# A change to a kernel

A Trainium2 kernel in raw Bass. Each change is traced through the code before it is run; then its result is given, and at the end why.

## The inputs

From the reference program:

~~~python
D_MODEL = 1024
BATCH = 1
SEQ = 512
DEPTH = 2
GRID_W = 64
CTX_LEN = 256
N_BRANCH = 3
MIX_W = 512
HEAD_DIM = 64
N_HEADS = MIX_W // HEAD_DIM
CONV_WIDTH = 3
D_DECAY_LORA = 64
D_AAA_LORA = 64
D_GATE_LORA = 128
NA_ROWS = 8
NA_COLS = 16
D_FF = -(-(8 * D_MODEL) // (3 * 256)) * 256
ROPE_THETA = 10000.0
EPS = 1e-6
LN_X_EPS = 64e-5
NEG_INF = -1e30
C_CONV = 3 * MIX_W
C_RWKV = 3 * MIX_W + D_DECAY_LORA + D_AAA_LORA
C_ATTN = 3 * MIX_W
C_GATE = N_BRANCH * D_MODEL
D_IN = C_CONV + C_RWKV + D_GATE_LORA + C_ATTN + C_GATE
IN_SPLITS = [C_CONV, C_CONV + C_RWKV, C_CONV + C_RWKV + D_GATE_LORA, C_CONV + C_RWKV + D_GATE_LORA + C_ATTN]
RWKV_SPLITS = [MIX_W, 2 * MIX_W, 3 * MIX_W, 3 * MIX_W + D_DECAY_LORA]
kernel_name = 'hybrid_conv_rwkv7_natten_dit'
_drawn_inputs = setup_inputs
def setup_inputs(seed: int = 0) -> dict:
    key = jax.random.key(seed)
    ks = jax.random.split(key, 26)
    f32 = jnp.float32
    def nrm(k, shape, s):
        return s * jax.random.normal(k, shape, f32)
    return {
        'x': nrm(ks[0], (BATCH, SEQ, D_MODEL), 1.0),
        'c': nrm(ks[1], (BATCH, D_MODEL), 1.0),
        'ctx': nrm(ks[2], (BATCH, CTX_LEN, D_MODEL), 1.0),
        'c_ctx': nrm(ks[3], (D_MODEL,), 1.0),
        'w_ada': nrm(ks[4], (DEPTH, D_MODEL, 6 * D_MODEL), D_MODEL ** -0.5),
        'b_ada': nrm(ks[5], (DEPTH, 6 * D_MODEL), 0.01),
        'norm_g': 1.0 + nrm(ks[6], (DEPTH, 4, D_MODEL), 0.05),
        'w_in': nrm(ks[7], (DEPTH, D_MODEL, D_IN), D_MODEL ** -0.5),
        'conv_w': nrm(ks[8], (DEPTH, CONV_WIDTH, MIX_W), CONV_WIDTH ** -0.5),
        'rwkv_mu': jax.random.uniform(ks[9], (DEPTH, 2, C_RWKV), f32, 0.0, 1.0),
        'rwkv_w0': jax.random.uniform(ks[10], (DEPTH, 2, MIX_W), f32, -6.0, 0.0),
        'rwkv_w2': nrm(ks[11], (DEPTH, 2, D_DECAY_LORA, MIX_W), 0.1 * D_DECAY_LORA ** -0.5),
        'rwkv_a0': nrm(ks[12], (DEPTH, 2, MIX_W), 0.1),
        'rwkv_a2': nrm(ks[13], (DEPTH, 2, D_AAA_LORA, MIX_W), 0.5 * D_AAA_LORA ** -0.5),
        'rwkv_kk': 0.85 + nrm(ks[14], (DEPTH, MIX_W), 0.05),
        'rwkv_ka': 1.0 + nrm(ks[15], (DEPTH, MIX_W), 0.05),
        'rwkv_rk': nrm(ks[16], (DEPTH, N_HEADS, HEAD_DIM), 0.1),
        'rwkv_g2': nrm(ks[17], (DEPTH, D_GATE_LORA, MIX_W), D_GATE_LORA ** -0.5),
        'lnx_g': 1.0 + nrm(ks[18], (DEPTH, MIX_W), 0.05),
        'lnx_b': nrm(ks[19], (DEPTH, MIX_W), 0.01),
        'na_rpb': nrm(ks[20], (DEPTH, N_HEADS, 2 * NA_ROWS - 1, 2 * NA_COLS - 1), 0.1),
        'w_up': nrm(ks[21], (DEPTH, N_BRANCH, MIX_W, D_MODEL), MIX_W ** -0.5),
        'w_o': nrm(ks[22], (DEPTH, D_MODEL, D_MODEL), D_MODEL ** -0.5),
        'w_ffn_in': nrm(ks[23], (DEPTH, D_MODEL, 2 * D_FF), D_MODEL ** -0.5),
        'w_ffn_out': nrm(ks[24], (DEPTH, D_FF, D_MODEL), D_FF ** -0.5),
    }
def setup_inputs(seed=0):
    import zlib
    import numpy as np
    out = dict(_drawn_inputs(seed))
    spreads = {}
    factors = {'rwkv_w2': 8.0, 'rwkv_a0': 5.367, 'lnx_g': 6.225, 'lnx_b': 46.086, 'na_rpb': 24.054}
    for name, (base, spread) in spreads.items():
        noise = np.random.default_rng([zlib.crc32(name.encode()), seed]).standard_normal(out[name].shape)
        drawn = base * np.exp(spread * noise) if base else spread * noise
        out[name] = __import__('jax').numpy.asarray(drawn.astype(out[name].dtype))
    for name, factor in factors.items():
        out[name] = (out[name] * factor).astype(out[name].dtype)
    return out
~~~

## The kernel

This version passes the check below. Parts that the changes do not touch are left out, as marked.

~~~python
import math
from contextlib import ExitStack
import numpy as np
import concourse.bass as bass
from concourse import mybir
D, SEQ, CTX, DEPTH, MIX, HD, FF = 1024, 512, 256, 2, 512, 64, 2816
P = 128
T = CTX + SEQ
GW, GR = 64, SEQ // 64
NROW, NCOL = 8, 16
KD, KM, NJ = D // P, MIX // P, FF // P
HP = MIX // P
CHUNK = 64
NBLK = T // P
SEGS = [(0, CTX), (CTX, T)]
DSEG = [[(0, CTX), (CTX, T)], [(SEQ, T), (0, SEQ)]]
QCOLS = 16
# ... lines 18 to 30 left out
GROUP = 16
# ... lines 32 to 46 left out
    first = [upper, lower, upper, upper]
# ... lines 48 to 68 left out
    def __init__(self, sem, passes=1, per=1, primed=0):
        self.sem, self.passes, self.per, self.primed = sem, passes, per, primed
        self.total = primed + passes * per
    def ready(self, use, i, k=1):
        return i * self.per + (use * self.total + self.primed + k)
    def free(self, use, i, k=1):
        return i * self.per + (use * self.total + k)
def program(nc, a, debug=None):
# ... lines 77 to 82 left out
    with ctx:
# ... lines 84 to 89 left out
        IDENT, MEAN_D, SAME, PERM = [glob[:, j * P:(j + 1) * P] for j in range(4)]
# ... lines 91 to 97 left out
        one = sb("one", 4)
# ... lines 99 to 116 left out
        banks = ctx.enter_context(nc.psum_tensor("banks", [P, 8 * 512], F))
        bank = [banks[:, i * 512:(i + 1) * 512] for i in range(8)]
# ... lines 119 to 130 left out
        BR = arena[:, 0:3 * HP * T].rearrange("p (n k t) -> p n k t", n=3, k=HP)
# ... lines 132 to 186 left out
        before, sofar = {}, [0] * 4
# ... lines 188 to 197 left out
        def products(outs, blocks, rhs, segs, done_before=None):
# ... lines 199 to 212 left out
        WIN_HI = [win_hi[:, s * 8 * P:(s + 1) * 8 * P] for s in range(3)]
        slab_split = [sem(f"slab_split_{s}") for s in range(2)]
        def hx_product(out, high, low, k, s):
            c0, c1 = SEGS[s]
            w = slice(k * P, (k + 1) * P)
            return split_products(out, high[:, w], low[:, w], MIX_HI[:, k, c0:c1], MIX_LO[:, k, c0:c1], k == 0, k == KD - 1)
        def hx_products(outs, slot, segs, done_before=None):
            for s in segs:
                for k in range(KD):
                    first, last = hx_product(outs[s], WIN_HI[slot], slots_r[slot], k, s)
# ... lines 223 to 226 left out
        def pair(i, width=(CTX, SEQ)):
            return [bank[i][:, 0:width[0]], bank[i + 1][:, 0:width[1]]]
# ... lines 229 to 232 left out
            def tile(name, l, j):
                return a[name][l, bass.ds(j, 1), :, :]
# ... lines 235 to 297 left out
        def ada_rows(slab, out, row=0):
            left = 2 * (GROUP - 1 - row)
# ... lines 300 to 366 left out
        def square(act, use, k, src, dst, reuse=True):
# ... lines 368 to 386 left out
        def stats_pe(pe, use, segs, tiles=range(KD)):
# ... lines 388 to 466 left out
        ZSEG = [(1, 1 + CTX), (2 + CTX, 2 + T)]
        def conv_step(dve, l, i, j):
            def tile(k, s):
                return CT[:, k, SEGS[s][0]:SEGS[s][1]]
# ... lines 471 to 495 left out
        LD = rw(2 * T).rearrange("p (d t) -> p d t", d=2)
        SG = rw(T)
        A_, V_, B_, K_, R_ = (0, 1), (3, 2), (4, 7), (5, 6), (8, 9)
# ... lines 499 to 503 left out
        TSEG = [(0, CTX), (CTX + 1, W1)]
        ZR_AT = rw.at
        ZR = [rw(T + 3) for _ in range(3)]
        WIDE_AT = rw.at
        wide = rw(10 * W1)
        TMP = [wide[:, i * W1:(i + 1) * W1] for i in range(8)]
        E2, E3 = [wide[:, i * W1:(i + 1) * W1] for i in (8, 9)]
        SMALL = rw(3 * P)
# ... lines 512 to 525 left out
        SPILL = [rw(T) for _ in range(3)]
# ... lines 527 to 533 left out
        def bonus(hq):
            return BR[:, 1, bass.ds(hq, 1), :].rearrange("p a t -> p (a t)")
        PRO, BODY, TAIL, ATT = "pro", "body", "tail", "attention"
        TILES_IN = {PRO: 11, BODY: 9, TAIL: 6, ATT: 4}
        FIRST_TILE = {(PRO, -1): 0}
# ... lines 539 to 543 left out
        NRW = FIRST_TILE[ATT, 0]
# ... lines 545 to 554 left out
        def tile_segs(l, g):
            kind, i = tile_kind(g)
            return [1] if l and (kind == "gate" or (kind == "side" and i % 6 < 4) or (kind == "head" and i == 1)) else [0, 1]
        def tile_bank(l, g, s):
            if len(tile_segs(l, g)) == 2:
                return s
            return 1 - sum(len(tile_segs(l, y)) == 1 for y in range(g)) % 2
# ... lines 562 to 568 left out
        def spill_no(g):
            first = NRW if g >= NRW else 0
            return sum(tile_kind(y)[0] != "head" for y in range(first, g))
        def rows_of(l, g):
            count = lambda st, t: {PRO: t >= 8, BODY: 1 + (t % 3 == 2), TAIL: 1 + t % 2, ATT: 2}[st]
# ... lines 574 to 579 left out
        class Filler:
            def __init__(self, steps):
                self.steps, self.spent = steps, 0.0
            def upto(self, share):
                while self.spent < share:
                    more = next(self.steps, None)
                    if more is None:
                        return
                    self.spent += more
        PERIOD, LAG, NB = 15, 8, HP * NBLK
        LEAD, LIVE = 15, 17
        def start_of(k):
            return PERIOD * (k // 2) + LAG * (k % 2)
        VISITS = {PRO: LEAD, BODY: NBLK // 2 * PERIOD}
        VISITS[TAIL] = start_of(NB - 1) + LIVE - LEAD - (HP - 1) * VISITS[BODY]
        FREE, AFTER = {PRO: 70, BODY: 0, TAIL: 0}, {PRO: 0, BODY: 0, TAIL: 14}
        LAST_OF_HEAD = start_of(NBLK - 1) + LIVE - 1 - LEAD
# ... lines 597 to 605 left out
        class Thread:
            def __init__(self, steps):
                self.steps = steps
                self.gap = next(steps, 1000)
            def upto(self, gap):
                while self.gap <= gap:
                    self.gap = next(self.steps, 1000)
# ... lines 613 to 624 left out
        small_free = Count(sem("small_weights_used"), HP + 1)
        pre_prod = Count(sem("prep_products"), HP, 2 * 8)
        pre_act = Count(sem("prep_activations"), HP, 2 * 8)
        pre_dve = Count(sem("prep_vector"), HP, 2 * 8)
# ... lines 629 to 637 left out
        rows_full = [sem(f"ada_rows_loaded_{b}") for b in range(2)]
        rows_used = [sem(f"ada_rows_multiplied_{b}") for b in range(2)]
        ada_taken = sem("block_ada_rows_taken")
# ... lines 641 to 652 stand in the diff
        def tile_steps(pe, l, g, segs, banks_of, mark, rows_due):
            slot = g % 3
            for s in segs:
                for k in range(KD):
# ... lines 657 to 659 left out
                    first, last = hx_product(tile_out(l, g, s), weights_high(g), slots_r[slot], k, s)
                    if banks_of.slot_before is not None:
                        first.then_inc(slab_used[banks_of.slot_before], 1)
                        banks_of.slot_before = None
                    if k == KD - 1:
# ... lines 665 to 670 stand in the diff
        def group_columns():
            return nc.tensor.matmul(bank[6][:, CTX:CTX + 2 * GROUP], BROW, pick[:, :], start=True, stop=True)
        def rows_pe(pe, c, banks_of):
            banks_of.free(0)
# ... lines 675 to 677 left out
            ada_rows(ROWS[c % 2], bank[6][:, 0:P], c % GROUP).then_inc(rows_used[c % 2], 1)
# ... lines 679 to 681 left out
        def rows_dve(dve, c):
            dve.wait_ge(rows_used[c % 2], c // 2 + 1)
            if c % GROUP == 0:
                if c:
                    group_bias(c // GROUP - 1)
                nc.vector.tensor_copy(BROW, bank[6][:, 0:P]).then_inc(ada_taken, 1)
            else:
                dve.drain()
                nc.vector.tensor_tensor(BROW, BROW, bank[6][:, 0:P], ALU.add).then_inc(ada_taken, 1)
# ... lines 691 to 700 left out
        def tile_round(act, l, g):
            wait_slab(act, l, "rwkv", g % 3, 0, g // 3)
            nc.scalar.activation(weights_high(g), slots[g % 3][:, :], ACT.Copy).then_inc(w_high.sem, 1)
        def tile_rest(pool, l, g):
            pool.wait_ge(w_high.sem, w_high.ready(l, g))
            for half in (slice(0, 4 * P), slice(4 * P, 8 * P)):
                last = nc.gpsimd.tensor_tensor(slots_r[g % 3][:, half], slots[g % 3][:, half], weights_high(g)[:, half], ALU.subtract)
# ... lines 708 to 714 stand in the diff
            lag = 1 if l else 3
            for k in range(KD + lag):
                if k < KD:
                    wait_normed(pe, 2 * l, k)
                    for x, segs in ((0, [0, 1]), (1, segs_of(l))):
                        if k == 0:
                            pe.wait_ge(slab_split[x], l + 1)
                        for s in segs:
                            _, last = hx_product(pair(2 * x)[s], LORA_HI[x], slots_r[LORA_SLOT[x]], k, s)
# ... lines 724 to 727 left out
                if k >= lag:
                    for s in tile_order(0):
                        _, last = hx_product(tile_out(l, 0, s), weights_high(0), slots_r[0], k - lag, s)
# ... lines 731 to 734 left out
        def lora_round(act, l, s):
            wait_slab(act, l, "lora", LORA_SLOT[s], 0, 0)
            nc.scalar.activation(LORA_HI[s], slots[LORA_SLOT[s]][:, :], ACT.Copy).then_inc(lora_high, 1)
# ... lines 738 to 747 left out
        def lora_act_(act, l):
# ... lines 749 to 756 left out
            for s in tile_order(0):
                act.wait_ge(seg_prod[s], seg_count(l, 0, s))
                nc.scalar.activation(ZR[0][:, ZSEG[s][0]:ZSEG[s][1]], tile_out(l, 0, s), ACT.Copy).then_inc(seg_taken[s], 1)
# ... lines 760 to 763 left out
        def lora_dve(dve, l):
# ... lines 765 to 771 left out
            for d in range(2):
# ... lines 773 to 777 left out
                for s in range(2):
                    (z0, z1), (c0, c1) = ZSEG[s], SEGS[s]
                    last = nc.vector.scalar_tensor_tensor(out=LD[:, d, c0:c1], in0=LD[:, d, c0:c1], scalar=vec[:, V_MUL + d:V_MUL + d + 1], in1=ZL[:, z0:z1],
                                                          op0=ALU.mult, op1=ALU.add)
                last.then_inc(lora_mix, 1)
            nc.vector.tensor_scalar(OMKA, vec[:, V_KA:V_KA + HP], -1.0, 1.0, ALU.mult, ALU.add)
# ... lines 784 to 791 stand in the diff
            at_bank = Banks(pe)
            g0 = FIRST_TILE[st, hp]
            where = [0]
            def mark(name):
                gap_of[l, st, hp, name] = where[0]
# ... lines 797 to 807 stand in the diff
                def rows_due(k):
                    for c in rows_of(l, g)[(k == 6):(k == 6) + 1] if k in (3, 6) else []:
                        rows_pe(pe, c, at_bank)
                        mark(("rows", c))
                        yield 0.5
                yield from tile_steps(pe, l, g, segs, at_bank, mark, rows_due)
                if part in (None, tile_order(g)[1]):
                    at_bank.slot_before = g % 3
            def decay_and_rate(d):
                if d == 0 and st == PRO:
# ... lines 818 to 919 stand in the diff
            elif st == BODY:
                free, busy = 0, weight(0, 9) + prep + read
            else:
# ... lines 923 to 937 stand in the diff
        def stage_act(act, l, st, hp, hq, chain):
            g0, nt = FIRST_TILE[st, hp], TILES_IN[st]
            at = lambda name: gap_of[l, st, hp, name]
            outs = [1, 0] if l == 0 else [1]
# ... lines 942 to 948 stand in the diff
                    kind, i = tile_kind(g)
                    segs = [s for s in tile_order(g) if s in tile_segs(l, g)]
                    y, b = spill_no(g), spill_no(g) % 3
                    for s in segs:
                        yield at((g, s))
                        if s == segs[0] and kind == "head" and g >= HEAD_AT[1]:
                            act.wait_ge(pre_dve.sem, pre_dve.ready(l, hq, 14))
                        if s == segs[0] and kind != "head" and (l or y >= 3):
                            act.wait_ge(spilled[b].sem, spilled[b].ready(l, y // 3 - 1, 16))
                        act.wait_ge(seg_prod[s], seg_count(l, g, s))
                        dst = ZR[i][:, ZSEG[s][0]:ZSEG[s][1]] if kind == "head" else SPILL[b][:, SEGS[s][0]:SEGS[s][1]]
                        nc.scalar.activation(dst, tile_out(l, g, s), ACT.Copy).then_inc(seg_taken[s], 1)
                    if kind != "head":
                        yield at((g, segs[-1])) + 1
                        act.wait_ge(seg_taken[segs[-1]], seg_count(l, g, segs[-1]))
                        lo = SEGS[min(segs)][0]
                        act.dma_start(tile_at(g)[:, lo:T], SPILL[b][:, lo:T]).then_inc(spilled[b].sem, 16)
# ... lines 966 to 987 stand in the diff
                    act.drain()
                    nc.scalar.activation(TMP[4], TMP[4], ACT.Exp, scale=-DECAY).then_inc(pre_act.sem, 1)
                    act.drain()
                    for (c0, c1), (k0, k1) in zip(TSEG, ((0, 4), (4, 12))):
# ... lines 992 to 1019 stand in the diff
            for i in range(FREE[st]):
                between(i)
            for v in range(VISITS[st]):
# ... lines 1023 to 1027 left out
        def stage_dve(dve, l, st, hp, hq, chain):
            g0 = FIRST_TILE[st, hp]
            at = lambda name: gap_of[l, st, hp, name]
            outs = [1, 0] if l == 0 else [1]
            both_done, lo, tlo = 2 // len(outs), SEGS[outs[-1]][0], TSEG[outs[-1]][0]
# ... lines 1033 to 1037 left out
            def preparation():
                mu = lambda d, o: vec[:, bass.ds(hq + (V_MU + (d * 3 + o) * HP), 1)]
                g, pace = -0.5, 0 if st == PRO else 0.5
# ... lines 1041 to 1053 left out
                    dve.drain()
                def mixed(o, d, out):
                    c = tlo if o == 0 else 0
# ... lines 1057 to 1063 stand in the diff
                    before_writing(1, d)
                    mix(1, d, TMP[1])
                    g += pace
# ... lines 1067 to 1071 left out
                    nc.vector.tensor_scalar(TMP[7], TMP[1], vec[:, bass.ds(hq + V_KK, 1)], None, ALU.mult).then_inc(pre_dve.sem, 1)
                    if d:
# ... lines 1074 to 1081 left out
                        g += pace
                        yield g
                        mix(2, d, TMP[2])
# ... lines 1085 to 1091 stand in the diff
                        sl = slice(None) if d == 0 else slice(None, None, -1)
                        nc.vector.tensor_tensor_scan(TMP[4][:, t0:t1][:, sl], KEEP[:, c0:c1], TMP[3][:, t0:t1][:, sl], 0.0, ALU.mult, ALU.add)
                    dve.drain()
                    g += pace
                    yield g
# ... lines 1097 to 1114 stand in the diff
                        before_writing(2, d)
                        mix(0, d, TMP[0])
                        g += pace
# ... lines 1118 to 1121 left out
                    dve.wait_ge(pre_act.sem, pre_act.ready(l, hq, k + 4))
# ... lines 1123 to 1128 left out
                    nc.vector.tensor_tensor(TMP[1], TMP[1], TMP[3], ALU.mult).then_inc(pre_dve.sem, 1)
                    g += pace
                    yield g
                    dve.wait_ge(pre_act.sem, pre_act.ready(l, hq, k + 8))
# ... lines 1133 to 1139 stand in the diff
                        g += pace
                        yield g
                        mixed(2, d, TMP[2]).then_inc(made.sem, 1)
                    g += pace
                    yield g
                    nc.vector.scalar_tensor_tensor(out=TMP[6][:, tlo:], in0=TMP[0][:, tlo:], scalar=vec[:, bass.ds(hq + V_RK, 1)], in1=TMP[1][:, tlo:], op0=ALU.mult, op1=ALU.mult)\
                      .then_inc(pre_dve.sem, 1)
                    g += pace
                    yield g
# ... lines 1149 to 1162 stand in the diff
                    g += pace
                    yield g
                    nc.vector.scalar_tensor_tensor(out=E3, in0=TMP[7], scalar=-1.0, in1=E3, op0=ALU.mult, op1=ALU.mult).then_inc(made.sem, 1)
# ... lines 1166 to 1171 left out
                    nc.vector.tensor_tensor(TMP[5], TMP[5], E2, ALU.mult).then_inc(made.sem, 1)
# ... lines 1173 to 1175 left out
            def readout():
                ready = hq if st == BODY else hp
                yield LAST_OF_HEAD if st == BODY else VISITS[TAIL] - 1
# ... lines 1179 to 1192 stand in the diff
                dve.drain()
                yield g + 0.5
                nc.vector.tensor_scalar(TMP[1][:, lo:T], TMP[1][:, lo:T], vec[:, bass.ds(hp + V_LG, 1)], vec[:, bass.ds(hp + V_LB, 1)], ALU.mult, ALU.add)
                dve.drain()
                yield g + 1
                nc.vector.tensor_tensor(TMP[1][:, lo:T], TMP[1][:, lo:T], bonus(hp)[:, lo:T], ALU.add)
                dve.drain()
                yield g + 1.5
                nc.vector.tensor_tensor(bonus(hp)[:, lo:T], TMP[1][:, lo:T], TMP[4][:, lo:T], ALU.mult).then_inc(post_dve.sem, 1)
            threads = ([Thread(preparation())] if st != TAIL else []) + ([Thread(readout())] if st != PRO else []) + [Thread(rows())]
# ... lines 1203 to 1214 left out
        def stage_sp(sp, l, st, hp, hq):
            stage = 0 if st == PRO else hp + 1
            def small_load(first):
                if not first:
                    sp.wait_ge(small_free.sem, small_free.ready(l, stage))
                j = 0 if first else stage + 1
                sp.dma_start(SMALL, a["w_small"][l, bass.ds(j, 1), :, :].rearrange("a p n -> p (a n)")).then_inc(small_full, 16)
            def store(o, d):
                src = (TMP[2], TMP[1], TMP[0], E3, TMP[5])[o]
                place = (V_, K_, R_, A_, B_)[o][d]
                sp.wait_ge(made.sem, made.ready(l, hq, 5 * d + o + 1))
                for s, (n0, n1) in enumerate(((0, 2), (2, NBLK))):
                    dst = ddx_dram[bass.ds(hq * (2 * NBLK) + 2 * n0, 2 * (n1 - n0)), :, place, :].rearrange("c p t -> p c t")
                    x = src[:, TSEG[s][0]:TSEG[s][1]].rearrange("p (c t) -> p c t", t=CHUNK)
                    sp.dma_start(dst, x if d == 0 else x[:, ::-1, :]).then_inc(stored[o].sem, 16)
# ... lines 1230 to 1247 left out
            g0 = FIRST_TILE[st, hp]
# ... lines 1249 to 1301 left out
            else:
                for t in range(6):
                    if t < 3:
                        stage_load(hp, t + 3)
                    if t == 2:
                        sp.wait_ge(post_dve.sem, post_dve.ready(l, hp - 1, 4))
# ... lines 1308 to 1327 left out
        def gram_banks(s, j):
            A, B, C, D = HOME[s]
# ... lines 1330 to 1332 left out
        def block_pe(pe, l, k):
            s, i, n = k % 2, k // 2, k % NBLK
            outputs = outputs_of(l, n)
            A, B, C, D = [bank[b] for b in HOME[s]]
# ... lines 1337 to 1452 left out
        def block_act(act, l, k):
            s, i, n, hp = k % 2, k // 2, k % NBLK, k // NBLK
            outputs = outputs_of(l, n)
            A, B, C, D = [bank[b] for b in HOME[s]]
# ... lines 1457 to 1499 left out
        def block_dve(dve, l, k):
            s, i, n = k % 2, k // 2, k % NBLK
            A, B, C, D = HOME[s]
# ... lines 1503 to 1568 left out
        def rwkv_pool(pool, l):
            tail = FIRST_TILE[TAIL, HP - 1]
            for g in range(2, NRW + 2):
                if g == tail + 3:
                    pool.wait_ge(made.sem, made.ready(l, HP - 1, 10))
                    for y in range(NT):
                        kind, i = tile_kind(y)
                        if kind == "side" and 3 <= i < 6:
                            done = spilled[spill_no(y) % 3]
# ... lines 1578 to 1585 left out
        at = Carve(WS0)
# ... lines 1587 to 1593 left out
        SM = [at(8) for _ in range(2)]
        assert at.at <= ZR_AT
        at = Carve(ZR_AT)
# ... lines 1597 to 1599 left out
        at = Carve(WIDE_AT + 5 * W1)
# ... lines 1601 to 1610 left out
        at = Carve(NJ * T + 2 * KD * T + 2 * 8 * P)
# ... lines 1612 to 1614 left out
        at = Carve(SPILL_ATT_AT)
# ... lines 1616 to 1649 left out
        def q_of(j0, hp, s=1):
# ... lines 1651 to 1657 left out
            def mark(name):
                gap_of[l, ATT, 0, name] = where[0]
# ... lines 1660 to 1665 left out
            def steps():
                for g in range(NRW, NT):
                    rows_left.extend(rows_of(l, g))
                    yield from tile_steps(pe, l, g, [s for s in (1, 0) if s in tile_segs(l, g)], at_bank, mark, rows_due)
                    at_bank.slot_before = g % 3
# ... lines 1671 to 1742 left out
        SCALE = HD ** -0.5
        def attn_act(act, l):
            at = lambda name: gap_of[l, ATT, 0, name]
            def rounding():
                for g in range(NRW + 2, NT):
                    yield at((g - 2, min(tile_segs(l, g))))
                    if g == NRW + 3:
                        rwkv_spilled(act, l)
                    tile_round(act, l, g)
            def eviction():
                for g in range(NRW, NT):
                    segs = [s for s in (1, 0) if s in tile_segs(l, g)]
                    y, b = spill_no(g), spill_no(g) % 2
                    for s in segs:
                        yield at((g, s))
                        if s == 1 and (l or y >= 2):
                            act.wait_ge(att_spilled[b].sem, att_spilled[b].ready(l, y // 2 - 1, 16))
                        act.wait_ge(seg_prod[s], seg_count(l, g, s))
                        nc.scalar.activation(SPILL_ATT[b][:, SEGS[s][0]:SEGS[s][1]], tile_out(l, g, s), ACT.Copy).then_inc(seg_taken[s], 1)
                    yield at((g, segs[-1])) + 1
                    act.wait_ge(seg_taken[segs[-1]], seg_count(l, g, segs[-1]))
                    lo = SEGS[min(segs)][0]
                    act.dma_start(tile_at(g)[:, lo:T], SPILL_ATT[b][:, lo:T]).then_inc(att_spilled[b].sem, 16)
# ... lines 1766 to 2454 left out
        cv, rk, lo, lg, qt, gt = win[0:12], win[12:24], win[24:25], win[25:26], win[26:38], win[38:62]
# ... lines 2456 to 2464 left out
        small = []
# ... lines 2466 to 2506 left out
~~~

## The check

Each version is built for the chip and then run in the instruction-level simulator with its race detector on. The run must end, and the outputs must be finite and agree with the reference within bounds. A version can fail by a data race, a semaphore race, a deadlock, NaN or inf, wrong values, a read of memory that it has not written, or a refusal by the build. The simulator fills memory that was never written with NaN and refuses most reads of bytes that still belong to an earlier tile.

## Change 1, to the kernel above

~~~diff
--- before.py
+++ after.py
@@ -641,12 +641,13 @@
         post_dve = Count(sem("readout_vector"), HP, 4, primed=4)
         post_pe = Count(sem("readout_products"), HP, 6)
         post_act = Count(sem("readout_activations"), HP, 6)
-        gap_of = {}
+        gap_of, place_of = {}, {}
         def weights_high(g):
             return WIN_HI[g % 3] if g < NRW + 3 else WIN_ATT[g % 2]
         class Banks:
             def __init__(self, pe):
                 self.pe, self.busy, self.slot_before = pe, [None, None], None
+                self.filling, self.left = 0, 1
             def free(self, s):
                 if self.busy[s] is not None:
                     self.pe.wait_ge(*self.busy[s])
@@ -665,6 +666,7 @@
                         last.then_inc(seg_prod[s], 1)
                         banks_of.busy[tile_bank(l, g, s)] = (seg_taken[s], seg_count(l, g, s))
                         mark((g, s))
+                    banks_of.filling, banks_of.left = tile_bank(l, g, s), KD - 1 - k
                     yield COST[s]
                     if s == 1:
                         yield from rows_due(k)
@@ -708,7 +710,7 @@
             last.then_inc(w_low.sem, 1)
         def tile_order(g):
             st, _, t = TILES[g]
-            return [0, 1] if (st, t) in ((BODY, 8), (TAIL, 5)) else [1, 0]
+            return [0, 1]
         LORA_SLOT = [3, 2]
         LORA_HI = [lora_hi[:, :], WIN_HI[2]]
         def lora_pe(pe, l):
@@ -784,8 +786,6 @@
         omka = sb("omka", HP)
         OMKA = omka[:, :]
         COST = [0.36, 0.68]
-        def sum_order(l, st, first_bonus=False):
-            return [0, 1] if l == 0 and st == BODY and not first_bonus else [1, 0]
         SHARE = [1.4 if r % LAG < 3 else 1.0 for r in range(PERIOD)]
         def stage_pe(pe, l, st, hp, hq, chain):
             stage = 0 if st == PRO else hp + 1
@@ -797,11 +797,14 @@
             outs = [1, 0] if l == 0 else [1]
             both_done = 2 // len(outs)
             def small(name, s, lhs, rhs, done, taken_by, count=1):
-                at_bank.free(s)
-                nc.tensor.matmul(pair(6)[s], lhs, rhs, start=True, stop=True).then_inc(done.sem, count)
-                at_bank.busy[s] = taken_by
-                mark(name)
-                return COST[s] * 1.25
+                b = 1 - at_bank.filling
+                at_bank.free(b)
+                place = place_of[l, st, hp, name, s] = bank[6 + b][:, 0:SEGS[s][1] - SEGS[s][0]]
+                nc.tensor.matmul(place, lhs, rhs, start=True, stop=True).then_inc(done.sem, count)
+                at_bank.busy[b] = taken_by
+                mark((name, s))
+                last_small[0] = where[0]
+                filler.spent += COST[s] * 1.25
             def tile(t, part=None):
                 g = g0 + t
                 segs = [s for s in tile_order(g) if s in tile_segs(l, g) and part in (None, s)]
@@ -818,102 +821,103 @@
                     pe.wait_ge(lora_act, l + 1)
                 if d == 0:
                     pe.wait_ge(small_full, (l * (HP + 1) + stage) * 16 + 16 if st == PRO else hp * 16 + (l * (HP + 1) + 2) * 16)
+                for n, (s, x) in enumerate(((1, 0), (1, 1), (0, 0), (0, 1))):
+                    r = slice(64 * x, 64 * x + 64)
+                    small(("both", d, x), s, SMALL[r, d * P:(d + 1) * P], LD[r, d, SEGS[s][0]:SEGS[s][1]], pre_prod, (pre_act.sem, pre_act.ready(l, hq, 8 * d + n + 1)))
+                    if n == 3 and d == 1 and st == PRO:
+                        nc.tensor.drain().then_inc(small_free.sem, 1)
+                    yield
+            def key_norm(d):
                 for i, s in enumerate((1, 0)):
-                    for x in range(2):
-                        r, b = slice(64 * x, 64 * x + 64), 1 - x
-                        at_bank.free(b)
-                        nc.tensor.matmul(bank[6 + b][:, 0:SEGS[s][1] - SEGS[s][0]], SMALL[r, d * P:(d + 1) * P], LD[r, d, SEGS[s][0]:SEGS[s][1]],
-                                         start=True, stop=True).then_inc(pre_prod.sem, 1)
-                        at_bank.busy[b] = (pre_act.sem, pre_act.ready(l, hq, 8 * d + 2 * i + x + 1))
-                    mark(("both", s, d))
-                    yield COST[s] * 1.25
-            def key_norm(d):
-                for i, s in enumerate(sum_order(l, st)):
                     if i == 0:
                         pe.wait_ge(pre_act.sem, pre_act.ready(l, hq, 8 * d + 5))
-                    yield small(("norm", d), s, SAME, TMP[6][:, TSEG[s][0]:TSEG[s][1]], pre_prod, (pre_dve.sem, pre_dve.ready(l, hq, 8 * d + 3 + i)))
+                    small(("norm", d), s, SAME, TMP[6][:, TSEG[s][0]:TSEG[s][1]], pre_prod, (pre_dve.sem, pre_dve.ready(l, hq, 8 * d + 3 + i)))
+                    yield
             def bonus_sum(d):
-                for i, s in enumerate([s for s in sum_order(l, st, d == 0) if s in outs]):
+                for i, s in enumerate(outs):
                     if i == 0:
                         pe.wait_ge(pre_dve.sem, pre_dve.ready(l, hq, 8 * d + 6))
-                    yield small(("bonus", d), s, SAME, TMP[6][:, TSEG[s][0]:TSEG[s][1]], pre_prod, (pre_dve.sem, pre_dve.ready(l, hq, 8 * d + 7 + i)), both_done)
+                    small(("bonus", d), s, SAME, TMP[6][:, TSEG[s][0]:TSEG[s][1]], pre_prod, (pre_dve.sem, pre_dve.ready(l, hq, 8 * d + 7 + i)), both_done)
+                    yield
             def gate_of_readout():
                 for s in outs:
-                    yield small("gt", s, SMALL[:, 2 * P:3 * P], SG[:, SEGS[s][0]:SEGS[s][1]], post_pe, (post_act.sem, post_act.ready(l, hp, 2 - s)), both_done)
-                nc.tensor.drain().then_inc(small_free.sem, 1)
+                    small("gt", s, SMALL[:, 2 * P:3 * P], SG[:, SEGS[s][0]:SEGS[s][1]], post_pe, (post_act.sem, post_act.ready(l, hp, 2 - s)), both_done)
+                    if s == outs[-1]:
+                        nc.tensor.drain().then_inc(small_free.sem, 1)
+                    yield
             def sum_of_readout(j):
                 for s in outs:
                     if s == 1:
                         pe.wait_ge(*((post_dve.sem, post_dve.ready(l, hp, 1)) if j == 0 else (post_act.sem, post_act.ready(l, hp, 3))))
-                    yield small(("sum", j), s, SAME, TMP[2 * j][:, SEGS[s][0]:SEGS[s][1]], post_pe,
-                                (post_dve.sem, post_dve.ready(l, hp, 3 - s)) if j == 0 else (post_act.sem, post_act.ready(l, hp, 5 - s)), both_done)
-            def steps():
+                    small(("sum", j), s, SAME, TMP[2 * j][:, SEGS[s][0]:SEGS[s][1]], post_pe,
+                          (post_dve.sem, post_dve.ready(l, hp, 3 - s)) if j == 0 else (post_act.sem, post_act.ready(l, hp, 5 - s)), both_done)
+                    yield
+            at_tile, last_small, last_call = [(0, 0)], [0], [False]
+            def tiles():
+                first = 0
                 if st == PRO:
                     for s in tile_order(0):
                         at_bank.busy[tile_bank(l, 0, s)] = (seg_taken[s], seg_count(l, 0, s))
                         mark((0, s))
                     at_bank.slot_before = 0
-                    yield from tile(1)
+                    first = 1
+                for t in range(first, TILES_IN[st]):
+                    if (st, t) == (TAIL, 5):
+                        while where[0] < VISITS[TAIL]:
+                            yield None
+                    for s in range(2):
+                        at_tile[0] = (t, s)
+                        yield from tile(t, s)
+            def reach(t, s):
+                while at_tile[0] < (t, s) and not last_call[0]:
+                    yield
+            def reach_gap(gap):
+                while where[0] < gap and not last_call[0]:
+                    yield
+            def smalls():
+                if st == PRO:
+                    yield from reach(2, 0)
                     yield from decay_and_rate(0)
-                    yield from tile(2)
+                    yield from reach(3, 0)
                     yield from key_norm(0)
-                    yield from tile(3)
+                    yield from reach(4, 0)
                     yield from bonus_sum(0)
-                    yield from tile(4)
+                    yield from reach(4, 1)
                     yield from decay_and_rate(1)
-                    nc.tensor.drain().then_inc(small_free.sem, 1)
-                    yield from tile(5)
+                    yield from reach(5, 1)
                     yield from key_norm(1)
-                    yield from tile(6)
+                    yield from reach(6, 1)
                     yield from bonus_sum(1)
-                    for t in range(7, 11):
-                        yield from tile(t)
                 elif st == BODY:
                     yield from decay_and_rate(0)
-                    yield from tile(0, 1)
+                    yield from reach_gap(last_small[0] + 2)
                     yield from key_norm(0)
-                    yield from tile(0, 0)
-                    yield from tile(1, 1)
-                    yield from tile(1, 0)
+                    yield from reach_gap(last_small[0] + 5)
                     yield from bonus_sum(0)
-                    yield from tile(2, 1)
+                    yield from reach_gap(last_small[0] + 2)
                     yield from decay_and_rate(1)
-                    yield from tile(2, 0)
-                    yield from tile(3, 1)
+                    yield from reach_gap(last_small[0] + 2)
                     yield from key_norm(1)
-                    yield from tile(3, 0)
-                    yield from tile(4, 1)
+                    yield from reach_gap(last_small[0] + 3)
                     yield from bonus_sum(1)
-                    yield from tile(4, 0)
-                    yield from tile(5)
+                    yield from reach_gap(last_small[0] + 4)
+                if st != PRO:
+                    if st == TAIL:
+                        yield from reach(4, 1)
                     yield from gate_of_readout()
-                    yield from tile(6)
-                    yield from tile(7)
-                    while where[0] <= LAST_OF_HEAD:
-                        yield None
+                    yield from reach_gap(LAST_OF_HEAD + 1 if st == BODY else VISITS[TAIL])
                     yield from sum_of_readout(0)
-                    summed = where[0]
-                    yield from tile(8, 0)
-                    while where[0] <= summed:
-                        yield None
+                    yield from reach_gap(last_small[0] + 2)
                     yield from sum_of_readout(1)
-                    yield from tile(8, 1)
-                else:
-                    for t in range(4):
-                        yield from tile(t)
-                    yield from gate_of_readout()
-                    yield from tile(4)
-                    while where[0] < VISITS[TAIL]:
-                        yield None
-                    yield from sum_of_readout(0)
-                    yield from tile(5, 0)
-                    yield from sum_of_readout(1)
-                    yield from tile(5, 1)
+            smalls_left = smalls()
+            def one_small():
+                if at_bank.left:
+                    next(smalls_left, None)
             def weight(t0, t1):
                 return sum(KD * sum(COST[s] for s in tile_segs(l, g0 + t)) + 0.5 * len(rows_of(l, g0 + t)) for t in range(t0, t1))
             out_cost = sum(COST[s] for s in outs)
             prep, read = 4 * 1.25 * sum(COST) + 2 * 1.25 * out_cost, 3 * 1.25 * out_cost
-            filler = Filler(steps())
+            filler = Filler(tiles())
             shares = [SHARE[(chain.visits + v) % PERIOD] for v in range(VISITS[st])]
             if st == PRO:
                 free, busy = weight(1, 9) + prep, weight(9, 11)
@@ -923,15 +927,21 @@
                 free, busy = 0, weight(0, 5)
             for i in range(FREE[st]):
                 where[0] = i
+                one_small()
                 filler.upto(free * (i + 1) / FREE[st])
             for v in range(VISITS[st]):
                 chain.visit()
                 where[0] = FREE[st] + v
+                one_small()
                 filler.upto(free + busy * sum(shares[:v + 1]) / sum(shares))
             for i in range(AFTER[st]):
                 where[0] = FREE[st] + VISITS[st] + i
+                one_small()
                 filler.upto(free + busy + (weight(5, 6) + read) * (i + 1) / AFTER[st])
             filler.upto(1e9)
+            last_call[0] = True
+            for _ in smalls_left:
+                pass
             nc.tensor.drain().then_inc(slab_used[at_bank.slot_before], 1)
             for s in range(2):
                 at_bank.free(s)
@@ -942,7 +952,7 @@
             both_done, lo = 2 // len(outs), SEGS[outs[-1]][0]
             def rounding():
                 for g in range(g0 + 2, g0 + nt + 2):
-                    yield at((g - 2, 1))
+                    yield at((g - 2, 0 if 0 in tile_segs(l, g - 2) else 1))
                     tile_round(act, l, g)
             def eviction():
                 for g in range(g0 + (st == PRO), g0 + nt):
@@ -966,22 +976,22 @@
             def preparation():
                 for d in range(2):
                     k = 8 * d
-                    yield at(("both", 1, d)) - 1
+                    yield at((("both", d, 0), 1)) - 1
                     act.preload_act_table_set(SIGMOID)
                     for i, s in enumerate((1, 0)):
-                        yield at(("both", s, d))
                         for x, dst, bias in ((0, TMP[3], V_W0), (1, TMP[5], V_A0)):
+                            yield at((("both", d, x), s))
                             if d == 1 and i == 0:
                                 act.wait_ge(*((pre_dve.sem, pre_dve.ready(l, hq, 5)) if x == 0 else (stored[4].sem, stored[4].ready(l, hq, 32))))
                             elif st == BODY and i == 0:
                                 act.wait_ge(*((post_dve.sem, post_dve.free(l, hp, 4)) if x == 0 else (stored[4].sem, stored[4].ready(l, hp, 64))))
                             act.wait_ge(pre_prod.sem, pre_prod.ready(l, hq, k + 2 * i + x + 1))
-                            nc.scalar.activation(dst[:, TSEG[s][0]:TSEG[s][1]], bank[7 - x][:, 0:SEGS[s][1] - SEGS[s][0]], ACT.Sigmoid,
+                            nc.scalar.activation(dst[:, TSEG[s][0]:TSEG[s][1]], place_of[l, st, hp, ("both", d, x), s], ACT.Sigmoid,
                                                  bias=vec[:, bass.ds(hq + (bias + d * HP), 1)]).then_inc(pre_act.sem, 1)
                     act.preload_act_table_set(LOGEXP)
                     act.wait_ge(pre_dve.sem, pre_dve.ready(l, hq, k + 1))
                     nc.scalar.activation(TMP[6], TMP[7], ACT.Square).then_inc(pre_act.sem, 1)
-                    yield max(at(("both", 0, d)) + (4 if st == PRO else 2), at(("norm", d)) - 1)
+                    yield max(at((("both", d, 1), 0)) + (4 if st == PRO else 2), at((("norm", d), 1)) - 1)
                     act.wait_ge(pre_dve.sem, pre_dve.ready(l, hq, k + 2))
                     nc.scalar.activation(E3, E3, ACT.Exp, scale=-DECAY)
                     nc.scalar.activation(E2, TMP[4], ACT.Exp, scale=DECAY)
@@ -992,28 +1002,29 @@
                         last_tok = TMP[4][:, c0:c1].rearrange("p (c t) -> p c t", t=CHUNK)[:, :, CHUNK - 1 if d == 0 else 0]
                         last = nc.scalar.activation(DC[:, bass.ds(hq * (4 * NBLK) + (d * 2 * NBLK + k0), k1 - k0)], last_tok, ACT.Copy)
                     last.then_inc(pre_act.sem, 1)
-                    yield at(("norm", d)) + 1
+                    yield at((("norm", d), 0)) + 1
                     act.wait_ge(pre_dve.sem, pre_dve.ready(l, hq, k + 4))
                     nc.scalar.activation(TMP[6], TMP[6], ACT.Ln)
                     act.drain()
                     nc.scalar.activation(TMP[6], TMP[6], ACT.Exp, scale=-0.5).then_inc(pre_act.sem, 1)
             def readout():
-                yield at("gt")
+                yield at(("gt", 1))
                 act.wait_ge(made.sem, made.ready(l, hq if st == BODY else hp, 8))
                 for s in outs:
+                    yield at(("gt", s))
                     act.wait_ge(post_pe.sem, post_pe.ready(l, hp, 2 - s))
-                    nc.scalar.activation(TMP[4][:, SEGS[s][0]:SEGS[s][1]], pair(6)[s], ACT.Copy).then_inc(post_act.sem, both_done)
-                yield at(("sum", 0)) + 1
+                    nc.scalar.activation(TMP[4][:, SEGS[s][0]:SEGS[s][1]], place_of[l, st, hp, "gt", s], ACT.Copy).then_inc(post_act.sem, both_done)
+                yield at((("sum", 0), outs[-1])) + 1
                 act.wait_ge(stored[0].sem, stored[0].ready(l, hq if st == BODY else hp, 64))
                 act.wait_ge(post_dve.sem, post_dve.ready(l, hp, 3))
                 nc.scalar.activation(TMP[2][:, lo:T], TMP[1][:, lo:T], ACT.Square).then_inc(post_act.sem, 1)
-                yield at(("sum", 1))
                 for s in outs:
+                    yield at((("sum", 1), s))
                     act.wait_ge(post_pe.sem, post_pe.ready(l, hp, 6 - s))
-                    nc.scalar.activation(TMP[3][:, SEGS[s][0]:SEGS[s][1]], pair(6)[s], ACT.Ln, scale=1.0 / HD, bias=one[:, 1:2]).then_inc(post_act.sem, both_done)
+                    nc.scalar.activation(TMP[3][:, SEGS[s][0]:SEGS[s][1]], place_of[l, st, hp, ("sum", 1), s], ACT.Ln, scale=1.0 / HD, bias=one[:, 1:2]).then_inc(post_act.sem, both_done)
                 act.drain()
                 nc.scalar.activation(TMP[3][:, lo:T], TMP[3][:, lo:T], ACT.Exp, scale=-0.5).then_inc(post_act.sem, 1)
-            threads = [Thread(eviction())] + ([Thread(preparation())] if st != TAIL else []) + ([Thread(readout())] if st != PRO else []) + [Thread(rounding())]
+            threads = ([Thread(preparation())] if st != TAIL else []) + ([Thread(readout())] if st != PRO else []) + [Thread(eviction()), Thread(rounding())]
             def between(gap):
                 for thread in threads:
                     thread.upto(gap)
@@ -1057,7 +1068,7 @@
                     return nc.vector.scalar_tensor_tensor(out=out[:, c:], in0=out[:, c:], scalar=mu(d, o), in1=ZR[HEAD_TILE[o]][:, 1 + c:1 + W1], op0=ALU.mult, op1=ALU.add)
                 for d in range(2):
                     k = 8 * d
-                    g = max(g + 1, at((g0, 0)) + 1) if st == PRO else g + 0.5
+                    g = max(g + 1, at((g0, 1)) + 1) if st == PRO else g + 0.5
                     yield g
                     if st == BODY and d == 0:
                         dve.drain()
@@ -1085,7 +1096,7 @@
                         g += pace
                         yield g
                         mixed(2, d, TMP[2]).then_inc(made.sem, 1)
-                    g = max(g + (1 if st == PRO else 0.5), at(("both", 0, d)) + 1)
+                    g = max(g + (1 if st == PRO else 0.5), at((("both", d, 0), 0)) + 1)
                     yield g
                     dve.wait_ge(pre_act.sem, pre_act.ready(l, hq, k + 3))
                     for (t0, t1), (c0, c1) in zip(TSEG, SEGS):
@@ -1097,18 +1108,18 @@
                     before_writing(3, d)
                     nc.vector.tensor_tensor(E3, TMP[4], TMP[3], ALU.subtract).then_inc(pre_dve.sem, 1)
                     if d == 0 and st == PRO:
-                        g = max(g + 1, at((g0 + 1, outs[-1])) + 1)
+                        g = max(g + 1, at((g0 + 1, 1)) + 1)
                         yield g
                         mix(0, d, TMP[0])
                         g += pace
                         yield g
                         mixed(0, d, TMP[0])
-                    assert g < at(("norm", d)), (st, hp, d, g, at(("norm", d)))
-                    g = at(("norm", d))
-                    yield g
-                    for i, s in enumerate(sum_order(l, st)):
+                    assert g < at((("norm", d), 1)), (st, hp, d, g, at((("norm", d), 1)))
+                    for i, s in enumerate((1, 0)):
+                        g = at((("norm", d), s))
+                        yield g
                         dve.wait_ge(pre_prod.sem, pre_prod.ready(l, hq, k + 5 + i))
-                        nc.vector.tensor_scalar(TMP[6][:, TSEG[s][0]:TSEG[s][1]], pair(6)[s], 1e-24, None, ALU.max).then_inc(pre_dve.sem, 1)
+                        nc.vector.tensor_scalar(TMP[6][:, TSEG[s][0]:TSEG[s][1]], place_of[l, st, hp, ("norm", d), s], 1e-24, None, ALU.max).then_inc(pre_dve.sem, 1)
                     if d == 0 and st != PRO:
                         g += pace
                         yield g
@@ -1133,7 +1144,7 @@
                     nc.vector.tensor_tensor(TMP[7], TMP[7], TMP[6], ALU.mult)
                     dve.drain()
                     if d == 0:
-                        g = max(g + 1, at((g0 + 2, 0)) + 1) if st == PRO else g + pace
+                        g = max(g + 1, at((g0 + 2, 1)) + 1) if st == PRO else g + pace
                         yield g
                         before_writing(0, d)
                         mix(2, d, TMP[2])
@@ -1149,14 +1160,14 @@
                     if l:
                         dve.drain()
                     nc.vector.tensor_tensor(TMP[1], TMP[1], E2, ALU.mult).then_inc(made.sem, 1)
-                    assert g < at(("bonus", d)), (st, hp, d, g, at(("bonus", d)))
-                    g = at(("bonus", d))
-                    yield g
-                    for i, s in enumerate([s for s in sum_order(l, st, d == 0) if s in outs]):
+                    assert g < at((("bonus", d), 1)), (st, hp, d, g, at((("bonus", d), 1)))
+                    for i, s in enumerate(outs):
+                        g = at((("bonus", d), s))
+                        yield g
                         (c0, c1), (t0, t1) = SEGS[s], TSEG[s]
                         dst = bonus(hq)[:, c0:c1] if d == 0 else TMP[6][:, c0:c1]
                         dve.wait_ge(pre_prod.sem, pre_prod.ready(l, hq, k + 7 + i))
-                        nc.vector.tensor_tensor(dst, pair(6)[s], TMP[2][:, t0:t1], ALU.mult).then_inc(pre_dve.sem, both_done)
+                        nc.vector.tensor_tensor(dst, place_of[l, st, hp, ("bonus", d), s], TMP[2][:, t0:t1], ALU.mult).then_inc(pre_dve.sem, both_done)
                     g += pace
                     yield g
                     nc.vector.tensor_tensor(TMP[0][:, tlo:], TMP[0][:, tlo:], TMP[4][:, tlo:], ALU.mult).then_inc(made.sem, 1)
@@ -1179,14 +1190,15 @@
                 dve.wait_ge(state_act.sem, state_act.ready(l, hp * NBLK + NBLK - 1, 4))
                 dve.wait_ge(stored[2].sem, stored[2].ready(l, ready, 64))
                 nc.vector.tensor_tensor(TMP[0][:, lo:T], YD[:, 0, lo:T], YD[:, 1, lo:T], ALU.add).then_inc(post_dve.sem, 1)
-                yield at(("sum", 0))
+                yield at((("sum", 0), 1))
                 dve.wait_ge(stored[1].sem, stored[1].ready(l, ready, 64))
                 for s in outs:
+                    yield at((("sum", 0), s))
                     c0, c1 = SEGS[s]
                     dve.wait_ge(post_pe.sem, post_pe.ready(l, hp, 4 - s))
-                    nc.vector.scalar_tensor_tensor(out=TMP[1][:, c0:c1], in0=pair(6)[s], scalar=-1.0 / HD, in1=TMP[0][:, c0:c1], op0=ALU.mult, op1=ALU.add)\
+                    nc.vector.scalar_tensor_tensor(out=TMP[1][:, c0:c1], in0=place_of[l, st, hp, ("sum", 0), s], scalar=-1.0 / HD, in1=TMP[0][:, c0:c1], op0=ALU.mult, op1=ALU.add)\
                       .then_inc(post_dve.sem, both_done)
-                g = at(("sum", 1)) + 1
+                g = at((("sum", 1), outs[-1])) + 1
                 yield g
                 dve.wait_ge(post_act.sem, post_act.ready(l, hp, 6))
                 nc.vector.tensor_tensor(TMP[1][:, lo:T], TMP[1][:, lo:T], TMP[3][:, lo:T], ALU.mult)
~~~

### Trace

1. The diff, in order.
- `place_of`, plus `Banks.filling` and `Banks.left`, are added, and `tile_steps` sets both after each k.
- `tile_order` becomes `[0, 1]` for every tile, and `sum_order` goes.
- `small` picks bank 6 or 7 by `1 - at_bank.filling`, and records the place and a gap per segment.
- `decay_and_rate`, `key_norm`, `bonus_sum`, the gate and the sums become steps of `smalls()`, one per gap. Tiles get their own generator.
- On ScalarE, `rounding` is keyed on segment 0 where there is one, preparation and readout run before eviction, and reads go through `place_of`.
- On VectorE, reads go through `place_of`, with one gap per segment.

2. Can a small product land in a bank where a tile is half accumulated? The small product has `start=True`. The Trainium skill's PSUM page says such a matmul clears the written bits of its whole bank, so sharing would lose partial sums. `banks_of.filling, banks_of.left = tile_bank(l, g, s), KD - 1 - k` stands before `yield COST[s]`. For k = 0 of segment 0 this gives filling 0, left 7, and the small product goes to bank 7. At k = 3, left is 4. At k = 7, left is 0 and `if at_bank.left` refuses. Both generators advance from one Python loop, so no tile starts between test and use.

3. First and last gaps. A new stage has filling 0, left 1, and no tile in flight, so bank 7 is taken. In PRO, `at_bank.busy` is set only when `tiles()` first runs, in the filler of gap 0. The smalls there begin with `reach(2, 0)`, which yields while `at_tile` is (0, 0), so no small product precedes that entry. After `filler.upto(1e9)` every tile is complete, so the final unguarded loop cannot meet an open sum.

4. Is each small product's bank freed by the right event? `at_bank.free(b)` then `at_bank.busy[b] = taken_by`. The "both" order is (1,0), (1,1), (0,0), (0,1) with `8 * d + n + 1`, so counts 1, 2, 3, 4. ScalarE loops s in (1, 0), x in 0, 1 and increments `pre_act` in that order, waiting on `k + 2 * i + x + 1`. Square is then count 5, which the norm waits for. The counts agree.

5. Norm and bonus. PE and VectorE both use (1, 0) for the norm, with `k + 5 + i` and `8 * d + 3 + i`. The bonus uses `outs` on both sides: in layer 0, i = 0, 1 gives 7 and 8. In layer 1 one product carries `both_done` = 2, satisfying the wait for 7 and moving the total to 8.

6. TMP[6] is overwritten by VectorE for segment 1 while PE may read it for segment 0. The slices `TSEG[0]` = (0, 256) and `TSEG[1]` from 257 are disjoint. Segment 0's write waits for count 6. No overlap remains.

7. Old places: a segment-1 product can now use bank 6 columns 0:512, which include `group_columns`' 256:288. `rows_dve` reads a group before `ada_taken` rises on a group's first row. The lines in `rows_pe` that issue the columns and set busy are left out. The old "both" products already wrote bank 6 at full width, and the printed lines show no new overlap.

8. Can ScalarE deadlock with eviction moved behind preparation? In a gap, PE issues the chain visit, one small product, then tiles. That small product needs its bank free, so it waits on evictions of earlier gaps only. Eviction pauses at `at((g, segs[-1])) + 1`. Segment 0 costs 8 × 0.36 = 2.88, while a BODY gap in layer 0 gets about 92.6 / 45 = 2.06 on average and about 2.5 at share 1.4, so the next segment ends in a later gap. No cycle appears.

9. Last call in BODY. `LAST_OF_HEAD` = 38 + 17 - 1 - 15 = 39. Sum 0 is at gaps 40 and 41, sum 1 at 43 and 44, out of 0..44. A gap skipped for left 0 pushes one into the last call, marked 44. There filling is 1 and bank 0 is needed. If tile 8's segment 0 were evicted in gap 44, ScalarE's readout would wait ahead of it. Segment 1 needs 5.44 plus rows, about three gaps, so segment 0 ends near 41. Unissued smalls only make tiles finish earlier. That closes in this budget.

10. The VectorE tail then has g = 45 to 46.5, past the last visit. Its finishing lines (1203 to 1214) are left out.

11. Do the build assertions hold? BODY direction 1: bonus ends at L, "both" runs at L+2..L+5, norm at L+7. The printed and likely hidden half steps bring VectorE to about L+6.5. This is tight, and some step lines are left out. Direction 1's bonus comes three gaps after its norm, against about 2 to 2.5 of steps.

12. ScalarE waits for `stored[4]` at L+3, with TMP[5] made near L+2. At norm + 1, ScalarE needs count 4, issued by VectorE at the norm's gap, and VectorE's wait for count 8 falls at or after that in BODY. In PRO pace 0 makes VectorE wait early, but its smalls sit in the 70 free gaps with no chain visits, and its rows only begin at t >= 8.

13. TAIL: tiles stop at `VISITS[TAIL]` = 40 until that gap. If left is 0 there, the small product is skipped, tile 5 starts, and the sums follow in 13 remaining gaps. Nothing sticks.

14. Layer 1 tiles of one segment: after [0, 1] the first single tile takes bank 7 again, where the previous segment sat. `tile_steps`' waiting lines are left out, but every bank owner is in `busy`. The eviction it waits for needs no later PE work. It costs time, not correctness.

15. Rounding moves to segment 0 of g-2, now its first segment, when tile g-3 has been issued whole. `wait_slab` still precedes the write. `slot_before` follows segment 1, the new last part, even when segment 0 is empty.

16. Weighing: no fault is certain. The riskiest new access is the small product beside an open tile sum, closed by `b = 1 - at_bank.filling` with `if at_bank.left`. The remaining doubt is the gap schedule: an assertion, or a wait cycle in hidden steps. The forecast is a pass.

Verdict before the run: it passes the check (chance of passing: 70 in 100).

### Result

The version passed the check. It also gave the right result on a Trainium2 chip.

## Why change 1 passed

A near version deadlocked:

~~~text
DeadlockException: Deadlock detected!
simulate(): machine quiescent with 18 timeline(s) still parked — deadlock:
  core 0 I-2041: parked on SemWait { wait: SyncWait { sync_type: semaphore, id: 174, ant_name: Some("prep_activations"), wait_mode: sem_ge_imm, wait_value: Some(25), wait_reg: None }, receive_overhead_ns: 12 }
  core 0 I-22071: parked on SemWait { wait: SyncWait { sync_type: semaphore, id: 193, ant_name: Some("ada_rows_multiplied_0"), wait_mode: sem_ge_imm, wait_value: Some(4), wait_reg: None }, receive_overhead_ns: 0 }
[cut]
~~~

From that version to this one:

~~~diff
--- before.py
+++ after.py
@@ -1025,5 +1025,5 @@
                 act.drain()
                 nc.scalar.activation(TMP[3][:, lo:T], TMP[3][:, lo:T], ACT.Exp, scale=-0.5).then_inc(post_act.sem, 1)
-            threads = [Thread(eviction())] + ([Thread(preparation())] if st != TAIL else []) + ([Thread(readout())] if st != PRO else []) + [Thread(rounding())]
+            threads = ([Thread(preparation())] if st != TAIL else []) + ([Thread(readout())] if st != PRO else []) + [Thread(eviction()), Thread(rounding())]
             def between(gap):
                 for thread in threads:
~~~

The weak place is ScalarE's order inside one gap. PE issues `one_small()` before `filler.upto`. With segment 1 filling bank 7, `b = 1 - at_bank.filling` puts the small product in bank 6. The same gap can then reach `rows_pe`, whose `banks_of.free(0)` waits for that product's reader, and then the segment's last matmul.

With `Thread(eviction())` first, ScalarE waits on `seg_prod` for that segment. PE cannot finish it until the Sigmoid in `preparation()` increments `pre_act`, and that Sigmoid is queued behind the eviction. The new list puts `preparation()` and `readout()` before `eviction()`.

The message fits. `prep_activations` 25 is 16 + 8 + 1: layer 0, `hq` 1, direction 1, first "both" product. `ada_rows_multiplied_0` reaches 4, that is `c // 2 + 1`, with c = 6, a row that PE never multiplied. By the printed `count`, and if numbering runs from zero, c = 6 is the second row of BODY tile 2, issued at k = 6, one step before the segment's end. The engines are likely PE and SP; the message names neither. The rule comes from the code: an in-order queue must not place a wait ahead of the instruction that lets its producer proceed.

The trace in hindsight. The forecast was right, but the hazard that the near version exposes was not closed by its reason. Step 8 asked about the moved eviction and should have decided it. It is false at "waits on evictions of earlier gaps only": `at_bank.busy[b] = taken_by` also makes a product wait for an earlier small product's reader. Its list "one small product, then tiles" also leaves out the row product, whose `banks_of.free(0)` can wait on the small product just issued. Step 7 met `rows_pe` only as an overlap of bytes. The recounts hold: 92.6 / 45 = 2.06, 39, and 40. Steps 7, 10, 11 and 14 rested partly on left-out lines, and step 9 on an estimate. The pass settles the assertions and schedule doubts for this build only.

To carry over. When products share banks with rows and tiles, list every product that can follow within one gap, and check that the reader's in-order queue frees each bank before it waits for anything issued behind that bank's wait.
